# A change to a kernel

A Trainium2 kernel in raw Bass. Each change is traced through the code before it is run; then its result is given, and at the end why.

## The inputs

From the reference program:

~~~python
D_MODEL = 2048
BATCH = 1
SEQ = 256
DEPTH = 2
N_DIFF_HEADS = 4
DIFF_HEAD_DIM = 128
DIFF_V_DIM = 2 * DIFF_HEAD_DIM
N_DIFF_MAPS = 2 * N_DIFF_HEADS
Q_BLOCK = 128
N_RET_HEADS = 4
RET_KEY_DIM = 256
RET_V_DIM = 256
RET_CHUNK = 128
ROPE_BASE = 10000.0
NUM_BUCKETS = 32
MAX_DISTANCE = 128
POOL_WINDOWS = (2, 4, 8, 16)
N_POOL_GROUPS = 4
POOL_GROUP_DIM = D_MODEL // N_POOL_GROUPS
D_FF = 5632
CONV_WIDTH = 3
EPS = 1e-6
NEG_INF = -1e30
DIFF_QK_WIDTH = N_DIFF_HEADS * 2 * DIFF_HEAD_DIM
DIFF_V_WIDTH = N_DIFF_HEADS * DIFF_V_DIM
RET_QK_WIDTH = N_RET_HEADS * RET_KEY_DIM
RET_V_WIDTH = N_RET_HEADS * RET_V_DIM
IN_SPLITS = (DIFF_QK_WIDTH, DIFF_QK_WIDTH, DIFF_V_WIDTH,
             RET_QK_WIDTH, RET_QK_WIDTH, RET_V_WIDTH, RET_V_WIDTH)
IN_WIDTH = sum(IN_SPLITS)
MIX_WIDTH = DIFF_V_WIDTH + RET_V_WIDTH
N_PAR_LAYERS = (DEPTH + 1) // 2
N_POOL_LAYERS = DEPTH // 2
kernel_name = "hybrid_diffattn_retention_pool_convffn"
_drawn_inputs = setup_inputs
def setup_inputs(seed: int = 0) -> dict:
    key = jax.random.key(seed)
    ks = jax.random.split(key, 20)
    f32 = jnp.float32
    nrm = lambda k, shape, s: jax.random.normal(k, shape, f32) * s
    return {
        "x": nrm(ks[0], (BATCH, SEQ, D_MODEL), 1.0),
        "rel_bias": nrm(ks[1], (NUM_BUCKETS, N_DIFF_MAPS), 0.5),
        "mix_norm": 1.0 + nrm(ks[2], (DEPTH, D_MODEL), 0.02),
        "ffn_norm": 1.0 + nrm(ks[3], (DEPTH, D_MODEL), 0.02),
        "final_norm": 1.0 + nrm(ks[4], (D_MODEL,), 0.02),
        "w_in": nrm(ks[5], (N_PAR_LAYERS, D_MODEL, IN_WIDTH), D_MODEL ** -0.5),
        "w_out": nrm(ks[6], (N_PAR_LAYERS, MIX_WIDTH, D_MODEL), MIX_WIDTH ** -0.5),
        "lam_q1": nrm(ks[7], (N_PAR_LAYERS, DIFF_HEAD_DIM), 0.1),
        "lam_k1": nrm(ks[8], (N_PAR_LAYERS, DIFF_HEAD_DIM), 0.1),
        "lam_q2": nrm(ks[9], (N_PAR_LAYERS, DIFF_HEAD_DIM), 0.1),
        "lam_k2": nrm(ks[10], (N_PAR_LAYERS, DIFF_HEAD_DIM), 0.1),
        "diff_subln": 1.0 + nrm(ks[11], (N_PAR_LAYERS, DIFF_V_DIM), 0.02),
        "pool_w": nrm(ks[12], (N_POOL_LAYERS, N_POOL_GROUPS, POOL_GROUP_DIM, POOL_GROUP_DIM), POOL_GROUP_DIM ** -0.5),
        "pool_scale": 1.0 + nrm(ks[13], (N_POOL_LAYERS, D_MODEL), 0.02),
        "w_up": nrm(ks[14], (DEPTH, D_MODEL, 2 * D_FF), D_MODEL ** -0.5),
        "conv_w": nrm(ks[15], (DEPTH, CONV_WIDTH, 2 * D_FF), CONV_WIDTH ** -0.5),
        "conv_b": nrm(ks[16], (DEPTH, 2 * D_FF), 0.01),
        "w_down": nrm(ks[17], (DEPTH, D_FF, D_MODEL), D_FF ** -0.5),
    }
def setup_inputs(seed=0):
    import zlib
    import numpy as np
    out = dict(_drawn_inputs(seed))
    spreads = {}
    factors = {'ffn_norm': 3.319,
     'final_norm': 2.865,
     'lam_k1': 3.146,
     'lam_q2': 3.07,
     'diff_subln': 5.341,
     'pool_scale': 4.934,
     'conv_b': 6.905}
    for name, (base, spread) in spreads.items():
        noise = np.random.default_rng([zlib.crc32(name.encode()), seed]).standard_normal(out[name].shape)
        drawn = base * np.exp(spread * noise) if base else spread * noise
        out[name] = __import__('jax').numpy.asarray(drawn.astype(out[name].dtype))
    for name, factor in factors.items():
        out[name] = (out[name] * factor).astype(out[name].dtype)
    return out
~~~

## The kernel

This version passes the check below. Parts that the changes do not touch are left out, as marked.

~~~python
import math
from contextlib import ExitStack
import concourse.bass as bass
from concourse import mybir
ALU = mybir.AluOpType
ACT = mybir.ActivationFunctionType
AX = mybir.AxisListType
F32 = mybir.dt.float32
F32R = mybir.dt.float32r
P = 128
EPS = 1e-6
# ... lines 12 to 18 stand in the diff
    D, S = xT.shape
    DT = D // P
    DEPTH = w_up.shape[0]
    FF = w_down.shape[1]
    FT = FF // P
    COLS = KT * P
    PAIRS = FF // COLS
    DN_UNITS = FF // COLS
    DN_GROUPS = D // COLS
    UP_UNITS = D // COLS
    BD = rel_bias.shape[1]
# ... lines 30 to 37 left out
    HALF = COLS // 2
# ... lines 39 to 41 left out
    ACC_AT = {a[2]: i for i, a in enumerate(ACCS)}
# ... lines 43 to 49 left out
    U_POOL = U_DN[0] + DN_UNITS * DN_GROUPS
    U_UP[1] = U_POOL + 4
    U_DN[1] = U_UP[1] + 8 * PAIRS
    G_OUT = ACC_OUT[-1]
    G_UP = [G_OUT + 4, 0]
    G_DN = [G_UP[0] + 2 * PAIRS, 0]
    G_POOL = G_DN[0] + DN_GROUPS
    G_UP[1] = G_POOL + 4
    G_DN[1] = G_UP[1] + 2 * PAIRS
    DN_USES = [(DN_UNITS - s + RAW_SLOTS - 1) // RAW_SLOTS for s in range(RAW_SLOTS)]
# ... lines 60 to 79 left out
    TURN = 32
    NEAR = [P + w for w in POOL_WINDOWS]
    ctx = ExitStack()
    with ctx:
        mixer = ExitStack()
        def sb(name, shape, dt=F32, stack=ctx):
            return stack.enter_context(nc.sbuf_tensor(name, shape, dt))
# ... lines 87 to 89 left out
        hi = sb("hi", [P, KT, COLS], F32R)
        lo = sb("lo", [P, KT, COLS], F32R)
        sqacc = sb("sqacc", [P, 4, S])
        sqt = sb("sqt", [P, 4, S])
        rstd = sb("rstd", [P, S + 2])
        rms = sb("rms", [P, S + 2])
        gains = sb("gains", [P, 5, DT])
# ... lines 97 to 103 left out
        with mixer:
# ... lines 105 to 107 left out
            bias = sb("bias", [P, BD, S], stack=mixer)
# ... lines 109 to 143 left out
        ps = ctx.enter_context(nc.psum_tensor("ps", [P, 8, 512], F32))
        def sem(name):
            return ctx.enter_context(nc.semaphore(name))
# ... lines 147 to 149 left out
        g_in = sem("g_in")
# ... lines 151 to 154 left out
        lo_done = sem("lo_done")
        w_used = sem("w_used")
        evacuated = sem("evacuated")
        h_hi = sem("h_hi")
# ... lines 159 to 218 left out
        gated = sem("gated")
        act_hi = sem("act_hi")
        act_lo = sem("act_lo")
        z_ready = sem("z_ready")
        pooled_mm = sem("pooled_mm")
        weighted = sem("weighted")
        x_rows = sem("x_rows")
        x_there = [sem(f"x_there{i}") for i in range(4)]
        tail_mm = sem("tail_mm")
# ... lines 228 to 233 stand in the diff
        rstd_mm = sem("rstd_mm")
        rstd_copied = sem("rstd_copied")
        scaler = sem("scaler")
        columns_mm = sem("columns_mm")
        columns_out = sem("columns_out")
        out_ready = sem("out_ready")
        out_pool = sem("out_pool")
        out_done = sem("out_done")
        turned_u = sqt[:, :, :].rearrange("p q e -> p (q e)")
# ... lines 243 to 249 left out
        hi_9, lo_9 = h[:, 0:KT, :], h[:, KT:2 * KT, :]
        x_turned_rows = yv[:, :, :].rearrange("p q e -> p (q e)")
        x_tok = x[:, 12:16, :].rearrange("p q e -> p (q e)")
        y_tok = u[:, :, :].rearrange("p (t k) s -> p t (k s)", t=2)
        LAST_BANK = 4 - 4 * ((G_DN[1] + 3) % 2)
        token = [slice(t * P, (t + 1) * P) for t in range(2)]
        RSTD_BANKS = ((5 - LAST_BANK, 3 + LAST_BANK),
                      (2 + LAST_BANK, 4 - LAST_BANK))
        rstd_b = rstd[:, 0:S]
        rstd_2 = rstd_b.unsqueeze(1).to_broadcast([P, 2, S])
        rstd_4 = rstd_b.unsqueeze(1).to_broadcast([P, 4, S])
        def acc_banks(i):
            return ps[:, 2 * (i % 2):2 * (i % 2) + 2, :]
        def by_block(view):
            return view.rearrange("p t (b s) -> p t b s", b=2)
        def mirrored(view):
            return by_block(view)[:, :, :, ::-1]
# ... lines 267 to 269 left out
        def wide_bank(G):
            return 4 - 4 * (G % 2)
        def x_piece(n, kt):
            return x_in[n] if kt == KT - 1 else x_tile[3 * n + kt]
# ... lines 274 to 277 left out
        def _(sp):
# ... lines 279 to 331 left out
            def move_mixed(g):
                sp.wait_ge(m_turned, g + 1)
                for b in range(4):
                    for q in range(4):
                        sp.dma_start(quads_m[q * TURN:(q + 1) * TURN, b * S:(b + 1) * S],
                                     turned_m[b * TURN:(b + 1) * TURN, q * S:(q + 1) * S]).then_inc(m_in[b], 16)
            wout = tiles(w_out[0])
            for n in range(16):
# ... lines 340 to 343 left out
                unit(wout, 4 * (n % 4), slice(g * COLS, (g + 1) * COLS), U_OUT + n, n % 4, KT * (U_OUT + n - 3))
            for l in range(DEPTH):
                if l == 1:
                    for g in range(4):
                        unit(tiles(pool_w[0, g]), 0, slice(0, COLS), U_POOL + g, g, free_at(U_POOL, g))
# ... lines 349 to 351 left out
                def up_units(i):
                    for gt in range(2):
                        for j in range(UP_UNITS):
                            n = U_UP[l] + 4 * gt + j
                            unit(wup, KT * j, bass.ds(i * COLS + gt * FF, COLS), n, j, i * (8 * KT) + KT * (n - 3))
                up_units(0)
                sp.wait_ge(evacuated, G_UP[l] + 1)
                for b in range(4):
                    for q in range(4):
                        sp.dma_start(quads_v[q * TURN:(q + 1) * TURN, b * S:(b + 1) * S],
                                     turned_v[b * TURN:(b + 1) * TURN, q * S:(q + 1) * S]).then_inc(v_there[b], 16)
                with sp.Fori(1, PAIRS) as i:
                    up_units(i)
                def down_unit(g, j):
                    unit(wdn, KT * j, bass.ds(g * COLS, COLS), U_DN[l], j % 4,
                         g * (DN_UNITS * KT) + free_at(U_DN[l], j))
                if l == 1:
                    for g in range(2):
                        for j in range(DN_UNITS):
                            down_unit(g, j)
                            if g == 1 and j == 4:
                                sp.wait_ge(x_rows, 1)
                                for b in range(4):
                                    for q in range(4):
                                        sp.dma_start(x_tok[b * TURN:(b + 1) * TURN, q * S:(q + 1) * S],
                                                     x_turned_rows[q * TURN:(q + 1) * TURN, b * S:(b + 1) * S]
                                                     ).then_inc(x_there[b], 16)
                with sp.Fori(2 * l, DN_GROUPS) as g:
                    for j in range(DN_UNITS):
                        down_unit(g, j)
            out_k = outT.rearrange("(k p) s -> p k s", p=P)
# ... lines 383 to 399 stand in the diff
                for kt in range(KT):
                    pe.wait_ge(lo_done, base + KT * n + kt + 1)
                    if ready is not None:
                        ready(kt)
                    mv = moving(kt)
                    def wide(m):
                        pe.matmul(ps[:, bank + m, :], hi[:, kt, m * P:(m + 1) * P], mv, start=first and kt == 0,
                                  stop=False, skip_group_check=True)
                    def narrow(m):
                        return pe.matmul(ps[:, bank + m, S:2 * S], lo[:, kt, m * P:(m + 1) * P], mv[:, 0:S],
                                         start=False, stop=last and kt == KT - 1, skip_group_check=True)
                    if in_rows is None or kt in in_rows:
                        for row in (0, 2):
                            wide(row)
                            wide(row + 1)
                            narrow(row)
                            mm = narrow(row + 1)
                    else:
                        for m in range(4):
                            wide(m)
                            mm = narrow(m)
                    mm.then_inc(w_used, 1)
# ... lines 422 to 445 stand in the diff
                    mm = pe.matmul(ps[:, bank, t:t + 1], sqacc[:, 0, token[t]], ones[:, 0:1], start=t == 0, stop=True,
                                   skip_group_check=True)
                mm.then_inc(base_mm, 1)
            def spread_rstd(t, banks):
                pe.wait_ge(token_rstd, t + 1)
                for b in banks:
                    pe.matmul(ps[:, b, 0:P], rms[:, 2 + t:3 + t].to_broadcast([P, P]), ident[:, :], start=True,
                              stop=True, skip_group_check=True).then_inc(rstd_mm, 1)
            def turn_back(t, bank):
                pe.wait_ge(scaler, t + 1)
                for m in range(4):
                    mm = pe.matmul(ps[:, bank + t, m * P:(m + 1) * P], y_tok[:, t, m * P:(m + 1) * P], yv[:, t, 0:P],
                                   start=m == 0, stop=True, skip_group_check=True)
                mm.then_inc(columns_mm, 1)
            def half_unit(n, acc, first, last, j):
                for kt in range(KT):
                    pe.wait_ge(lo_done, KT * n + kt + 1)
                    for a in range(2):
                        mv = h[:, 8 * j + 2 * kt + a, :]
                        for m in range(2):
                            c = slice(a * HALF + m * P, a * HALF + (m + 1) * P)
                            pe.matmul(acc[:, m, :], hi[:, kt, c], mv, start=first and kt == 0 and a == 0, stop=False,
                                      skip_group_check=True)
                        for m in range(2):
                            c = slice(a * HALF + m * P, a * HALF + (m + 1) * P)
                            mm = pe.matmul(acc[:, m, S:2 * S], lo[:, kt, c], mv[:, 0:S], start=False,
                                           stop=last and kt == KT - 1 and a == 1, skip_group_check=True)
                    mm.then_inc(w_used, 1)
            def first_unit(n, acc):
                for kt in range(KT):
                    t = KT * n + kt
                    pe.wait_ge(hi_done, t + 1)
                    pe.wait_ge(h_hi, t + 1)
                    for b in range(2):
                        pe.matmul(acc[:, b, :], h[:, t, b * P:(b + 1) * P], hi[:, kt, :], start=t == 0, stop=False,
                                  skip_group_check=True)
                    pe.wait_ge(lo_done, t + 1)
                    for b in range(2):
                        pe.matmul(acc[:, b, :], h[:, t, b * P:(b + 1) * P], lo[:, kt, :], start=False, stop=False,
                                  skip_group_check=True)
                    pe.wait_ge(h_lo, t + 1)
                    for b in range(2):
                        mm = pe.matmul(acc[:, b, :], h[:, t, S + b * P:S + (b + 1) * P], hi[:, kt, :], start=False,
                                       stop=n == 3 and kt == KT - 1, skip_group_check=True)
                    mm.then_inc(w_used, 1)
            def token_unit(n, acc, first, last, j, ready=None, src=h, base=0):
                for kt in range(KT):
# ... lines 493 to 495 left out
                    for t in range(2):
                        xh = src[:, KT * j + kt, t * P:(t + 1) * P]
                        xl = src[:, KT * j + kt, S + t * P:S + (t + 1) * P]
                        pe.matmul(acc[:, t, :], xh, hi[:, kt, :], start=first and kt == 0, stop=False,
                                  skip_group_check=True)
                        pe.matmul(acc[:, t, :], xh, lo[:, kt, :], start=False, stop=False, skip_group_check=True)
                        mm = pe.matmul(acc[:, t, :], xl, hi[:, kt, :], start=False, stop=last and kt == KT - 1,
                                       skip_group_check=True)
                    mm.then_inc(w_used, 1)
            def sum_squares(n, bank):
                pe.wait_ge(sq_added, SQ_BASE[n + 1])
                if n != 2:
                    mm = pe.matmul(ps[:, bank, 0:S], ones[:, :], sqacc[:, 0, :], start=True, stop=True,
                                   skip_group_check=True)
                if n in (0, 2):
                    for t in range(2):
                        mm = pe.matmul(ps[:, bank, S + t:S + t + 1], sqacc[:, 0, t * P:(t + 1) * P], ones[:, 0:1],
                                       start=n == 2 and t == 0, stop=True, skip_group_check=True)
                mm.then_inc(norm_sum, 1)
            def scores(a):
# ... lines 516 to 523 left out
                for m in range(2):
                    t = 2 * (a % 2) + m
                    pe.matmul(ps[:, 4 + m, 0:S], q[:, t, P:2 * P], k[:, t, :], start=True, stop=True,
                              skip_group_check=True)
                    mm = pe.matmul(ps[:, 4 + m, S:S + P], q[:, t, 0:P], k[:, t, 0:P], start=False, stop=True,
                                   skip_group_check=True)
                mm.then_inc(score_mm, 1)
            def turn(a):
# ... lines 532 to 534 left out
                for c in range(3):
                    mm = pe.matmul(ps[:, 6, c * P:(c + 1) * P], am[:, c * P:(c + 1) * P], flip[:, :], start=c == 0,
                                   stop=True, skip_group_check=True)
                mm.then_inc(turned, 1)
            def attend(a):
# ... lines 540 to 544 left out
                for t in range(2):
                    c = slice((a % 2) * HEAD_V + t * P, (a % 2) * HEAD_V + (t + 1) * P)
                    o = ps[:, 7, t * S:(t + 1) * S]
                    pe.matmul(o[:, 0:P], v[:, 0, c], amT[:, 2 * P:3 * P], start=t == 0, stop=True,
                              skip_group_check=True)
                    pe.matmul(o[:, P:2 * P], v[:, 0, c], amT[:, 0:P], start=False, stop=False, skip_group_check=True)
                    mm = pe.matmul(o[:, P:2 * P], v[:, 1, c], amT[:, P:2 * P], start=False, stop=True,
                                   skip_group_check=True)
                mm.then_inc(head_mm, 1)
            def head_squares(n):
# ... lines 555 to 559 left out
                pe.matmul(ps[:, 6, 0:S], ones[:, :], sqo[:, 0, :], start=True, stop=True,
                          skip_group_check=True).then_inc(ssq_mm, 1)
            def ret_scores(r):
# ... lines 563 to 568 left out
                for t in range(2):
                    i = 2 * (r % 2) + t
                    pe.matmul(ps[:, 4, 0:S], k[:, i, 0:P], q[:, i, :], start=t == 0, stop=t == 1,
                              skip_group_check=True)
                    mm = pe.matmul(ps[:, 4, S:S + P], k[:, i, P:2 * P], q[:, i, P:2 * P], start=False, stop=t == 1,
                                   skip_group_check=True)
# ... lines 575 to 631 left out
            for g in range(4):
                G = G_OUT + g
# ... lines 634 to 646 left out
            for l in range(DEPTH):
                if l == 1:
                    def pool_tokens(g):
# ... lines 650 to 653 left out
                        for m in range(4):
# ... lines 655 to 658 left out
                            mm = pe.matmul(out[:, P:2 * P], z[:, 1, c], pool_m[:, g, S:S + P], start=False, stop=True,
                                           skip_group_check=True)
# ... lines 661 to 676 left out
                def up(i, first):
                    for gt in range(2):
                        G = G_UP[l] + gt
# ... lines 680 to 693 left out
                for g in range(DN_GROUPS):
                    G = G_DN[l] + g
# ... lines 696 to 711 left out
        def _(sc_e):
            a_ = nc.scalar
# ... lines 714 to 721 left out
            def h_one(g, m, gain):
                t = g * 4 + m
                a_.activation(h[:, t, 0:S], x[:, t, :], ACT.Copy, scale=gains[:, gain, t:t + 1]).then_inc(h_hi, 1)
# ... lines 725 to 746 left out
            def root(n, bank):
                sc_e.wait_ge(norm_sum, n + 1)
                w = NORM_COLS[n]
                a_.activation(rms[:, w], ps[:, bank, w], ACT.Sqrt, scale=1.0 / D, bias=eps[:, :]).then_inc(rms_done, 1)
            def exps(a):
                sc_e.wait_ge(negmaxed, a + 1)
                for b, cols in enumerate((slice(0, S), slice(S, S + P))):
                    for m in range(2):
                        i = 2 * b + m
                        a_.activation(sc[:, m, cols], sc[:, m, cols], ACT.Exp, bias=negmx[:, i:i + 1],
                                      accum_out=den[:, i:i + 1]).then_inc(exped, 1)
            def keep_turned(a):
# ... lines 759 to 761 left out
                a_.activation(amT[:, :], ps[:, 6, 0:384], ACT.Copy).then_inc(turned_sb, 1)
            def keep_head(n):
# ... lines 764 to 767 left out
                a_.activation(heads[:, 2 * i:2 * i + 2, :], ps[:, 7, :].rearrange("p (t s) -> p t s", t=2),
# ... lines 769 to 771 left out
                a_.activation(sqo[:, :, :], ps[:, 7, :].rearrange("p (t s) -> p t s", t=2),
                              ACT.Square).then_inc(head_kept, 1)
            def head_root(lo_h, hi_h):
                sc_e.wait_ge(ssq_kept, hi_h)
                c = slice(lo_h % 4, lo_h % 4 + hi_h - lo_h)
                a_.activation(ssq[:, c, :], ssq[:, c, :], ACT.Sqrt, scale=1.0 / HEAD_V, bias=eps[:, :]).then_inc(head_rms, 1)
            def first_half_in(i):
                _, _, n, units = ACCS[i]
                sc_e.wait_ge(w_used, KT * (n + units))
                a_.activation(acc_out(i), acc_banks(i)[:, :, 0:S], ACT.Copy).then_inc(half_in, 1)
            def ret_gate(g):
                sc_e.wait_ge(evacuated, G_OUT - 1 + g)
                a_.activation(gate[:, 4 * g:4 * g + 4, :], gate[:, 4 * g:4 * g + 4, :], ACT.Silu).then_inc(gated_r, 1)
            def mixed_hi(n):
                sc_e.wait_ge(mix_f32, 2 * (n + 1))
                a_.activation(mixed[:, 2 * n:2 * n + 2, 0:S], mt[:, :, :], ACT.Copy).then_inc(mix_hi, 1)
            sc_e.dma_start(gains[:, :, :], norm_g).then_inc(g_in, 16)
            sc_e.dma_start(x[:, 1], xT.rearrange("(k p) s -> p k s", p=P)[:, 1]).then_inc(x_piece(0, 1), 16)
            sc_e.wait_ge(setup, 2)
            a_.activation(spare[:, :], eps[:, :], ACT.Copy)
            for n in range(2):
# ... lines 793 to 807 stand in the diff
                    h_one(n, kt, 0)
                    sc_e.wait_ge(w_piece(n, kt), 16)
                    sc_e.wait_ge(w_used, KT * (n - 1) + kt + 1)
                    a_.activation(hi[:, kt, :], raw[:, n, kt, :], ACT.Copy).then_inc(hi_done, 1)
            def beside_hi(n):
                def between(kt):
                    for i, (_, high, _) in enumerate(HEAD_MIX):
                        if 4 * n + kt == high:
                            mixed_hi(i)
                    if n == 33 and kt == 2:
# ... lines 818 to 824 left out
                    if n in (8, 33, 54):
                        a_.activation(spare[:, :], eps[:, :], ACT.Exp if n == 8 else ACT.Sqrt if n == 33 else ACT.Silu)
                    if n == 9:
                        sc_e.wait_ge(lam_sum, 1)
                        a_.activation(lamp[:, 2:4], ps[:, 5, 0:2], ACT.Exp).then_inc(lam_exp, 1)
# ... lines 830 to 833 left out
            for n in range(4, U_OUT):
# ... lines 835 to 841 left out
                if n == 7:
                    root(0, 7)
                    sc_e.wait_ge(strip_mm, 1)
                    a_.activation(strip, ps[0:BD, 4, 0:SPAN], ACT.Copy).then_inc(strip_sb, 1)
                    sc_e.wait_ge(strip_sb, 1)
                    sc_e.dma_start(scratch, strip).then_inc(strip_out, 16)
                if n == 9:
                    sc_e.wait_ge(strip_out, 16)
                    sc_e.dma_start(bias[:, :, :], bass.AP(scratch.tensor, 0, [[1, P], [SPAN, BD], [1, S]])
# ... lines 851 to 888 left out
            def conv0(q, i, l, gt, ms=range(4)):
                y = yg if gt else yv
                sc_e.wait_ge(u_ready, q + 1)
                for m in ms:
                    t = i * 4 + gt * FT + m
                    a_.activation(y[:, m, :], u[:, m, :], ACT.Identity, scale=cw[:, l, bass.ds(t, 1), 2],
                                  bias=cw[:, l, bass.ds(t, 1), 3]).then_inc(y0, 1)
# ... lines 896 to 912 left out
            for l in range(DEPTH):
                if l == 1:
                    def project_out(g, ts=range(2)):
# ... lines 916 to 918 left out
                        for t in ts:
                            a_.activation(z_of[g][:, t, :], ps[:, POOL_BANKS[g] + t, :], ACT.Copy,
                                          scale=rstd[:, S + t:S + t + 1]).then_inc(z_ready, 1)
# ... lines 922 to 1014 left out
                def weigh(kt, g):
                    t = 4 * g - 4 + kt
                    sc_e.wait_ge(sq_ready, 4 * 4 + g)
                    a_.activation(x[:, t, :], x[:, t, :], ACT.Copy, scale=gains[:, 4, t:t + 1]).then_inc(weighted, 1)
                for g in range(1, DN_GROUPS):
                    for j in range(DN_UNITS):
                        s = j % 4
                        between = None
                        if j == 6 and l == 0:
                            between = lambda kt: h_one(g - 1, kt, 2)
                        if j == 7 and l == 0 and g == 3:
                            a_.activation(spare[:, :], eps[:, :], ACT.Sqrt)
# ... lines 1027 to 1029 left out
                        if l == 1 and g == 3 and j >= DN_UNITS - 2:
                            sc_e.wait_ge(raw_full[s], uses)
                            for kt in range(KT):
                                if j == DN_UNITS - 1:
                                    sc_e.wait_ge(w_used, g * (DN_UNITS * KT) + KT * (U_DN[1] + j - 2) + kt + 1)
                                a_.activation((hi if j == DN_UNITS - 1 else hi_9)[:, kt, :], raw[:, s, kt, :],
                                              ACT.Copy).then_inc(hi_done, 1)
                            continue
                        w_hi(U_DN[l] + j, g * (DN_UNITS * KT), s, uses, between)
                        if j == 5:
                            sc_e.wait_ge(evacuated, g + G_DN[l])
                            square(2 * l + 2, g - 1)
            a_.activation(spare[:, :], eps[:, :], ACT.Sqrt)
            def token_root(t):
                sc_e.wait_ge(rows_added, t + 1)
                a_.activation(sqt[:, 2 * t:2 * t + 2, :].rearrange("p k s -> p (k s)"), y_tok[:, t, :], ACT.Square,
                              accum_out=rms[:, 6 + t:7 + t]).then_inc(rows_squared, 1)
                sc_e.wait_ge(rows_squared, t + 1)
                sc_e.wait_ge(base_ready, 1)
                a_.activation(rms[:, t:t + 1], rms[:, 6 + t:7 + t], ACT.Sqrt, scale=1.0 / D,
                              bias=rms[:, 4 + t:5 + t]).then_inc(token_rms, 1)
            def copy_rstd(t):
                sc_e.wait_ge(rstd_mm, (1, 3)[t])
                bank = RSTD_BANKS[t][1]
                a_.activation(rstd[:, token[t]], ps[:, bank, 0:P], ACT.Copy).then_inc(rstd_copied, 1)
            def weigh_columns():
                sc_e.wait_ge(columns_mm, 2)
# ... lines 1057 to 1065 stand in the diff
            sc_e.dma_start(outT.rearrange("(k p) s -> p k s", p=P)[:, 12:16, token[1]], yg[:, :, token[1]]).then_inc(out_done, 16)
        @block.vector
        def _(ve):
            def w_lo(n, base, slot, kts=range(KT), between=None):
                for kt in kts:
                    ve.wait_ge(hi_done, base + KT * n + kt + 1)
                    ve.tensor_tensor(lo[:, kt, :], raw[:, slot, kt, :], hi[:, kt, :].bitcast(F32),
                                     ALU.subtract).then_inc(lo_done, 1)
                    if between is not None:
                        between(kt)
            def add_squares(n, g):
# ... lines 1077 to 1079 left out
                ve.tensor_tensor(sqacc[:, :, :], sqacc[:, :, :], sqt[:, :, :], ALU.add).then_inc(sq_added, 1)
            def fold_squares(n):
                ve.wait_ge(sq_added, SQ_BASE[n] + SQ_GROUPS[n] - 1)
                ve.tensor_tensor(sqacc[:, 0:2, :], sqacc[:, 0:2, :], sqacc[:, 2:4, :], ALU.add).then_inc(sq_added, 1)
                ve.wait_ge(sq_added, SQ_BASE[n] + SQ_GROUPS[n])
                ve.tensor_tensor(sqacc[:, 0, :], sqacc[:, 0, :], sqacc[:, 1, :], ALU.add).then_inc(sq_added, 1)
            def fold_last(step):
                if step == 0:
                    ve.wait_ge(sq_ready, 4 * 3)
                    ve.tensor_tensor(sqt[:, 0:2, :], sqt[:, 0:2, :], sqt[:, 2:4, :], ALU.add).then_inc(sq_added, 1)
                if step == 1:
                    ve.wait_ge(sq_added, SQ_BASE[3] - 2)
                    ve.tensor_tensor(sqt[:, 0, :], sqt[:, 0, :], sqt[:, 1, :], ALU.add).then_inc(sq_added, 1)
                if step == 2:
                    ve.wait_ge(sq_added, SQ_BASE[3] - 1)
                    ve.tensor_tensor(sqacc[:, 0, :], sqacc[:, 0, :], sqt[:, 0, :], ALU.add).then_inc(sq_added, 1)
            def h_lo_group(n, g, gain, ms=range(4)):
                for m in ms:
                    t = 4 * g + m
                    ve.wait_ge(h_hi, H_BASE[n] + t + 1)
                    ve.scalar_tensor_tensor(h[:, t, S:2 * S], x[:, t, :], gains[:, gain, t:t + 1],
                                            h[:, t, 0:S].bitcast(F32), ALU.mult, ALU.subtract).then_inc(h_lo, 1)
            def invert(n, kt=None):
                w = NORM_COLS[n]
                if kt is None:
# ... lines 1105 to 1112 left out
            def take_out(i):
                G, t, n, units = ACCS[i]
                acc = acc_banks(i)
                kind = GROUPS[G][1]
                if kind == "t":
                    ve.wait_ge(w_used, KT * (n + units))
                    for t in range(2):
                        last = ve.tensor_scalar(vb[G // 3 % 2][:, t, :], acc[:, t, :], rstd[:, S + t:S + t + 1], None, ALU.mult)
# ... lines 1121 to 1130 left out
            def turn_first_rows():
                ve.wait_ge(w_used, KT * 4)
                rows = acc_banks(0).rearrange("p t (m q f) -> p q (t m) f", m=4, q=4)
                ve.transpose(turned_f.rearrange("p (q k s) -> p q k s", q=4, k=8), rows).then_inc(first_turned, 1)
            def turn_rows(G):
                ve.wait_ge(w_used, KT * (4 * G + 4))
                rows = acc_banks(ACC_AT[4 * G]).rearrange("p t (m q f) -> p q (t m) f", m=4, q=4)
# ... lines 1138 to 1197 left out
            def mix_attn(n):
# ... lines 1199 to 1203 left out
                for t in range(2):
                    ve.scalar_tensor_tensor(mt[:, t, :], heads[:, 2 * n + t, :], sub[:, t:t + 1], ssq[:, n, :],
                                            ALU.mult, ALU.mult).then_inc(mix_f32, 1)
            def norm_ret(n):
                ve.wait_ge(head_rstd, 2 * (n + 1))
                hs = heads[:, 2 * (n - 4):2 * (n - 4) + 2, :]
                r = ssq[:, n - 4, :].unsqueeze(1).to_broadcast([P, 2, S])
                ve.tensor_tensor(hs, hs, r, ALU.mult).then_inc(ret_normed, 1)
            def mix_ret(n):
# ... lines 1213 to 1216 left out
                ve.tensor_tensor(mt[:, :, :], heads[:, 2 * i:2 * i + 2, :], gate[:, 2 * i:2 * i + 2, :],
                                 ALU.mult).then_inc(mix_f32, 2)
# ... lines 1219 to 1223 left out
            def decay_scores(r):
# ... lines 1225 to 1229 left out
                ve.tensor_tensor(sc[:, 0, 0:S], ps[:, 4, 0:S], dec[:, r, :], ALU.mult).then_inc(decayed, 1)
                ve.tensor_tensor(sc[:, 0, S:S + P], ps[:, 4, S:S + P], dec[:, r, 0:P], ALU.mult).then_inc(decayed, 1)
            def turn_mixed(g):
                ve.wait_ge(w_used, KT * (U_OUT + 4 * (g + 1)))
                b = wide_bank(G_OUT + g)
                rows = ps[:, b:b + 2, :].rearrange("p t (m q f) -> p q (t m) f", m=4, q=4)
                ve.transpose(turned_m.rearrange("p (q k s) -> p q k s", q=4, k=8), rows).then_inc(m_turned, 1)
            def add_turned_mixed(g, t):
                for q in range(4):
                    ve.wait_ge(m_in[q], 64 * (g + 1))
                quads = quads_m.rearrange("p (b t m s) -> p t m b s", b=4, t=2, m=4)[:, t]
                xs = x[:, 4 * g:4 * g + 4, t * P:(t + 1) * P].rearrange("p m (b s) -> p m b s", b=4)
                ve.tensor_tensor(xs, quads, xs, ALU.add).then_inc(evacuated if t else m_first, 1)
            def add_mixed(g):
                ve.wait_ge(w_used, KT * (U_OUT + 4 * (g + 1)))
                b, xs = wide_bank(G_OUT + g), x[:, 4 * g:4 * g + 4, :]
                ve.tensor_tensor(xs, ps[:, b:b + 4, 0:S], xs, ALU.add).then_inc(x_half, 1)
                ve.wait_ge(x_half, 1)
                ve.tensor_tensor(xs, ps[:, b:b + 4, S:2 * S], xs, ALU.add).then_inc(evacuated, 1)
# ... lines 1249 to 1254 stand in the diff
                    h_lo_group(0, n, 0, [kt])
            def beside_lo(n):
                def between(kt):
                    if n == 5 and kt == 2:
                        add_squares(0, 1)
                    if n == 6 and kt == 0:
                        add_squares(0, 2)
                    if n == 6 and kt == 2:
                        add_squares(0, 3)
                    if n == 8:
# ... lines 1265 to 1281 left out
            for n in range(4, U_OUT):
# ... lines 1283 to 1287 left out
                if n == 5:
                    ve.wait_ge(c_in, 16 * N_CONST)
                    ve.tensor_tensor(lamp[:, 0:2], lamv[:, 0:2], lamv[:, 2:4], ALU.mult).then_inc(lam_prod, 1)
                    ve.tensor_scalar(sub[:, :], sub[:, :], 1.0 - LAM_INIT, None, ALU.mult).then_inc(setup, 1)
# ... lines 1292 to 1355 left out
            def turn_first(l):
# ... lines 1357 to 1360 left out
                rows = ps[:, b:b + 2, :].rearrange("p t (m q f) -> p q (t m) f", m=4, q=4)
# ... lines 1362 to 1373 left out
            def turn_up(unit_end, Gp):
                ve.wait_ge(w_used, unit_end)
                b = wide_bank(Gp)
                rows = ps[:, b:b + 2, :].rearrange("p t (m q f) -> p q (t m) f", m=4, q=4)
# ... lines 1378 to 1410 left out
            def turn_down(l, g, step):
                ve.wait_ge(w_used, KT * (U_DN[l] + DN_UNITS * (g + 1)))
                b, tok, feat = wide_bank(G_DN[l] + g), step // 4 * TURN, step % 4 * TURN
                rows = ps[tok:tok + TURN, b:b + 2, :].rearrange("p t (m f) -> p t m f", m=4)[:, :, :, feat:feat + TURN]
                cols = u[feat:feat + TURN, :, :].rearrange("p m (t s) -> p t m s", t=2)[:, :, :, tok:tok + TURN]
                ve.transpose(cols, rows).then_inc(x_turned, 1)
            def add_turned(l, g):
                xs = x[:, 4 * g:4 * g + 4, :]
                ve.wait_ge(x_turned, 16 * (3 * l + g + 1))
                ve.tensor_tensor(xs, u[:, :, :], xs, ALU.add).then_inc(evacuated, 1)
            def add_down(l, g):
                ve.wait_ge(w_used, KT * (U_DN[l] + DN_UNITS * (g + 1)))
                b, xs = wide_bank(G_DN[l] + g), x[:, 4 * g:4 * g + 4, :]
# ... lines 1424 to 1426 left out
            for l in range(DEPTH):
                if l == 1:
                    def pool_out(g):
                        ve.wait_ge(pooled_mm, g + 1)
                        b = POOL_BANKS[g]
                        for m in range(4):
                            t = 4 * g + m
                            last = ve.scalar_tensor_tensor(x[:, t, :], ps[:, b + m // 2, (m % 2) * S:(m % 2 + 1) * S],
# ... lines 1435 to 1508 left out
                for j in range(DN_UNITS):
                    w_lo(U_DN[l] + j, 0, j % 4)
                    if j == 0:
                        turn_up(KT * U_DN[l], G_DN[l] - 1)
# ... lines 1513 to 1525 left out
                for g in range(1, DN_GROUPS):
                    for j in range(DN_UNITS):
# ... lines 1528 to 1532 left out
                        if l == 1 and g == 3 and j == DN_UNITS - 2:
                            for kt in range(KT):
                                ve.wait_ge(hi_done, KT * (U_DN[1] + DN_UNITS * g + j) + kt + 1)
                                ve.tensor_tensor(lo_9[:, kt, :], raw[:, j % 4, kt, :], hi_9[:, kt, :].bitcast(F32),
                                                 ALU.subtract).then_inc(lo_done, 1)
                        else:
                            w_lo(U_DN[l] + DN_UNITS * g + j, 0, j % 4, between=between)
                        if j == 4:
                            add_turned(l, g - 1)
                        if j == 8 and g > 1:
                            add_squares(2 * l + 2, g - 1)
                        if j == 9 and g == 3:
                            fold_squares(2 * l + 2)
# ... lines 1546 to 1571 stand in the diff
                ve.tensor_tensor(yg[:, :, token[0]], cols, gains[:, 4, 12:16].unsqueeze(2).to_broadcast([P, 4, P]),
                                 ALU.mult).then_inc(columns_out, 1)
            ve.wait_ge(base_mm, 1)
            ve.tensor_scalar(rms[:, 4:6], ps[:, wide_bank(G_DN[1] + 4), 0:2], 1.0 / D, EPS, ALU.mult, ALU.add
                             ).then_inc(base_ready, 1)
            for b in range(4):
                ve.wait_ge(x_there[b], 64)
# ... lines 1579 to 1589 stand in the diff
            g_ = nc.gpsimd
            rot_n = [0]
            def rotate(buf, i):
                t1, t2 = buf[:, 2 * i, :], buf[:, 2 * i + 1, :]
                def mark(ins):
                    ins.then_inc(rotA, 1)
                    rot_n[0] += 1
                if rot_n[0]:
                    pool_e.wait_ge(rotated, rot_n[0])
                g_.tensor_tensor(rot[:, 0, :], t1, cos[:, :], ALU.mult)
                g_.tensor_tensor(rot[:, 1, :], t2, sin[:, :], ALU.mult)
                g_.tensor_tensor(rot[:, 2, :], t1, sin[:, :], ALU.mult)
                mark(g_.tensor_tensor(t2, t2, cos[:, :], ALU.mult))
                pool_e.wait_ge(rotA, rot_n[0])
                g_.tensor_tensor(t1, rot[:, 0, :], rot[:, 1, :], ALU.subtract)
                g_.tensor_tensor(t2, rot[:, 2, :], t2, ALU.add).then_inc(rotated, 1)
            pool_e.wait_ge(table_in, 16 * N_TABLE)
            for part in range(2):
                pool_e.wait_ge(evacuated, 10 + 5 * part + 2)
                rotate(qb[part], 0)
                rotate(qb[part], 1)
                pool_e.wait_ge(evacuated, 10 + 5 * part + 4)
                rotate(kb[part], 0)
                rotate(kb[part], 1)
            pool_e.wait_ge(weighted, 12)
            for t in range(2):
                pool_e.wait_ge(rstd_copied, t + 1)
                g_.tensor_tensor(x[:, 8:12, token[t]], x[:, 8:12, token[t]],
                                 rstd[:, token[t]].unsqueeze(1).to_broadcast([P, 4, P]), ALU.mult).then_inc(out_pool, 1)
# ... lines 1619 to 1651 left out
    S = a["x"].shape[1]
# ... lines 1653 to 1688 left out
~~~

## The check

Each version is built for the chip and then run in the instruction-level simulator with its race detector on. The run must end, and the outputs must be finite and agree with the reference within bounds. A version can fail by a data race, a semaphore race, a deadlock, NaN or inf, wrong values, a read of memory that it has not written, or a refusal by the build. The simulator fills memory that was never written with NaN and refuses most reads of bytes that still belong to an earlier tile.

## Change 1, to the kernel above

~~~diff
--- before.py
+++ after.py
@@ -12,7 +12,7 @@
 LAM_INIT = 0.8 - 0.6 * math.exp(-0.3 * 0)
 POOL_WINDOWS = (2, 4, 8, 16)
 RAW_SLOTS = 4
-WARM_UP = 8
+WARM_UP = 7
 KT = 4
 def trunk_kernel(nc, xT, rel_bias, norm_g, w_in, w_out, lam, subln, pool_w, pool_scale,
                  w_up, conv, w_down, bucket_onehot, rot_cos, rot_sin, decay, pool_matrix, ident_in, flip_in, outT):
@@ -228,6 +228,7 @@
         base_mm = sem("base_mm")
         base_ready = sem("base_ready")
         rows_added = sem("rows_added")
+        part_added = sem("part_added")
         rows_squared = sem("rows_squared")
         token_rms = sem("token_rms")
         token_rstd = sem("token_rstd")
@@ -383,17 +384,23 @@
             def rows_out_of(t, g):
                 src = yg[:, :, token[t]] if g == 3 else x[:, 4 * g:4 * g + 4, token[t]]
                 sp.dma_start(out_k[:, 4 * g:4 * g + 4, token[t]], src).then_inc(out_done, 16)
-            for t in range(2):
-                sp.wait_ge(out_ready, 2 * t + 1)
-                rows_out_of(t, 0)
-                sp.wait_ge(out_ready, 2 * t + 2)
-                rows_out_of(t, 1)
-                sp.wait_ge(out_pool, t + 1)
-                rows_out_of(t, 2)
-                if not t:
-                    sp.wait_ge(columns_out, 1)
-                    rows_out_of(0, 3)
-            sp.wait_ge(out_done, 16 * 8)
+            sp.wait_ge(out_ready, 1)
+            rows_out_of(0, 0)
+            sp.wait_ge(out_pool, 1)
+            rows_out_of(0, 2)
+            sp.wait_ge(out_ready, 2)
+            rows_out_of(0, 1)
+            sp.wait_ge(columns_out, 1)
+            rows_out_of(0, 3)
+            for part in range(2):
+                sp.wait_ge(out_ready, 3 + part)
+                sp.dma_start(out_k[:, 2 * part:2 * part + 2, token[1]], x[:, 2 * part:2 * part + 2, token[1]]
+                             ).then_inc(out_done, 16)
+            sp.wait_ge(out_ready, 5)
+            rows_out_of(1, 1)
+            sp.wait_ge(out_pool, 2)
+            rows_out_of(1, 2)
+            sp.wait_ge(out_done, 16 * 9)
         @block.tensor
         def _(pe):
             def wide_unit(n, base, bank, first, last, moving, ready=None, in_rows=None):
@@ -422,24 +429,31 @@
             def opening(j):
                 return (0, 3) if j == 0 else ()
             def last_units(n, acc, bank):
+                def products(t, j, kt, cols, out, opened=True):
+                    k = KT * (DN_UNITS - 2 + j) + kt
+                    w_high, w_low = (hi if j else hi_9)[:, kt, cols], (lo if j else lo_9)[:, kt, cols]
+                    xh, xl = act[:, k, t * P:(t + 1) * P], act[:, k, S + t * P:S + (t + 1) * P]
+                    last = j == 1 and kt == KT - 1
+                    pe.matmul(out, xh, w_high, start=not opened, stop=False, skip_group_check=True)
+                    pe.matmul(out, xh, w_low, start=False, stop=False, skip_group_check=True)
+                    return pe.matmul(out, xl, w_high, start=False, stop=last, skip_group_check=True)
                 pe.wait_ge(evacuated, G_DN[1] + 3)
-                for t in range(2):
-                    for j in range(2):
-                        for kt in range(KT):
-                            if not t:
-                                pe.wait_ge(lo_done, KT * (n + j) + kt + 1)
-                            k = KT * (DN_UNITS - 2 + j) + kt
-                            w_high, w_low = (hi if j else hi_9)[:, kt, :], (lo if j else lo_9)[:, kt, :]
-                            xh, xl = act[:, k, t * P:(t + 1) * P], act[:, k, S + t * P:S + (t + 1) * P]
-                            pe.matmul(acc[:, t, :], xh, w_high, start=False, stop=False, skip_group_check=True)
-                            pe.matmul(acc[:, t, :], xh, w_low, start=False, stop=False, skip_group_check=True)
-                            mm = pe.matmul(acc[:, t, :], xl, w_high, start=False, stop=j == 1 and kt == KT - 1,
-                                           skip_group_check=True)
-                        if not t and not j:
-                            base_sums(bank)
-                        if t and not j:
-                            spread_rstd(0, RSTD_BANKS[0][1:])
-                    mm.then_inc(tail_mm, 1)
+                for j in range(2):
+                    for kt in range(KT):
+                        pe.wait_ge(lo_done, KT * (n + j) + kt + 1)
+                        mm = products(0, j, kt, slice(0, COLS), acc[:, 0, :])
+                    if not j:
+                        base_sums(bank)
+                mm.then_inc(tail_mm, 1)
+                for kt in range(KT):
+                    products(1, 0, kt, slice(0, COLS), acc[:, 1, :])
+                spread_rstd(0, RSTD_BANKS[0][1:])
+                for kt in range(KT):
+                    mm = products(1, 1, kt, slice(0, HALF), acc[:, 1, 0:HALF])
+                mm.then_inc(tail_mm, 1)
+                for kt in range(KT):
+                    mm = products(1, 1, kt, slice(HALF, COLS), ps[:, bank + 3, 0:HALF], kt > 0)
+                mm.then_inc(tail_mm, 1)
             def base_sums(bank):
                 pe.wait_ge(sq_added, SQ_BASE[5])
                 for t in range(2):
@@ -793,15 +807,14 @@
                 for kt in range(KT):
                     if n or kt:
                         sc_e.wait_ge(x_piece(n, kt), 16)
+                        if not n and kt == 1:
+                            sc_e.wait_ge(g_in, 16)
+                            sc_e.wait_ge(h_hi, 1)
                         h_one(n, kt, 0)
                     sc_e.wait_ge(w_piece(n, kt), 16)
                     if n:
                         sc_e.wait_ge(w_used, kt + 1)
                     a_.activation(hi[:, kt, :], raw[:, n, kt, :], ACT.Copy).then_inc(hi_done, 1)
-                    if not n and not kt:
-                        sc_e.wait_ge(g_in, 16)
-                        sc_e.wait_ge(x_piece(n, kt), 16)
-                        h_one(n, kt, 0)
             for n in range(2, 4):
                 sc_e.wait_ge(x_in[n], 16)
                 for kt in range(KT):
@@ -1057,9 +1070,17 @@
                 for m in range(4):
                     a_.activation(yg[:, m, token[1]], ps[:, wide_bank(G_DN[1] + 4) + 3, m * P:(m + 1) * P], ACT.Copy,
                                   scale=gains[:, 4, 12 + m:13 + m]).then_inc(columns_out, 1)
+            def token_root_by_parts():
+                for part in range(2):
+                    sc_e.wait_ge(rows_added, 2 + part)
+                    a_.activation(sqt[:, 2 + part, :], y_tok[:, 1, part * HALF:(part + 1) * HALF], ACT.Square,
+                                  accum_out=rms[:, 7 + part:8 + part]).then_inc(rows_squared, 1)
+                sc_e.wait_ge(rows_squared, 3)
+                sc_e.wait_ge(base_ready, 2)
+                a_.activation(rms[:, 1:2], rms[:, 8:9], ACT.Sqrt, scale=1.0 / D, bias=rms[:, 9:10]).then_inc(token_rms, 1)
             token_root(0)
             copy_rstd(0)
-            token_root(1)
+            token_root_by_parts()
             copy_rstd(1)
             weigh_columns()
             sc_e.wait_ge(columns_out, 5)
@@ -1249,6 +1270,9 @@
             ve.memset(ones[:, :], 1.0).then_inc(setup, 1)
             ve.memset(eps[:, :], EPS).then_inc(setup, 1)
             ve.memset(relb[NB:NB + 1, :], 1.0).then_inc(setup, 1)
+            ve.wait_ge(g_in, 16)
+            ve.wait_ge(x_piece(0, 0), 16)
+            ve.tensor_scalar(h[:, 0, 0:S], x[:, 0, :], gains[:, 0, 0:1], None, ALU.mult).then_inc(h_hi, 1)
             for n in range(4):
                 for kt in range(KT):
                     w_lo(n, 0, n, [kt])
@@ -1546,26 +1570,42 @@
                         if l == 1 and g == 1 and j == 0:
                             ve.transpose(x_turned_rows.rearrange("p (b k c) -> p b k c", b=4, k=8),
                                          x[:, 12:16, :].rearrange("p m (t b s) -> p b (m t) s", t=2, b=4)).then_inc(x_rows, 1)
+            def old_rows(t):
+                return x_tok.rearrange("p (q m t c) -> p t q m c", q=4, m=4, t=2)[:, t]
+            def by_quads(view):
+                return view.rearrange("p (m q c) -> p q m c", q=4, c=TURN)
             def add_rows(t):
                 ve.wait_ge(tail_mm, t + 1)
-                rows = ps[:, wide_bank(G_DN[1] + 3) + t, :].rearrange("p (m q c) -> p q m c", m=4, q=4)
-                old = x_tok.rearrange("p (q m t c) -> p t q m c", q=4, m=4, t=2)[:, t]
-                ve.tensor_tensor(y_tok[:, t, :].rearrange("p (m q c) -> p q m c", m=4, q=4), rows, old,
+                rows = by_quads(ps[:, wide_bank(G_DN[1] + 3) + t, :])
+                added = ve.tensor_tensor(by_quads(y_tok[:, t, :])[:, :, 0:2] if t else by_quads(y_tok[:, t, :]),
+                                         rows[:, :, 0:2] if t else rows, old_rows(t)[:, :, 0:2] if t else old_rows(t), ALU.add)
+                added.then_inc(rows_added, 1)
+                if t:
+                    ve.tensor_tensor(by_quads(y_tok[:, 1, :])[:, :, 2:4], rows[:, :, 2:4], old_rows(1)[:, :, 2:4],
+                                     ALU.add).then_inc(part_added, 1)
+            def add_last_part():
+                ve.wait_ge(tail_mm, 3)
+                ve.wait_ge(part_added, 1)
+                ve.tensor_tensor(y_tok[:, 1, HALF:COLS], ps[:, wide_bank(G_DN[1] + 4) + 3, 0:HALF], y_tok[:, 1, HALF:COLS],
                                  ALU.add).then_inc(rows_added, 1)
+            def first_part_base():
+                ve.wait_ge(rows_squared, 2)
+                ve.scalar_tensor_tensor(rms[:, 9:10], rms[:, 7:8], 1.0 / D, rms[:, 5:6], ALU.mult, ALU.add
+                                        ).then_inc(base_ready, 1)
             def token_inverse(t):
                 ve.wait_ge(token_rms, t + 1)
                 ve.reciprocal(rms[:, 2 + t:3 + t], rms[:, t:t + 1]).then_inc(token_rstd, 1)
                 ve.wait_ge(token_rstd, t + 1)
                 ve.tensor_scalar(yv[:, t, 0:P], ident[:, :], rms[:, 2 + t:3 + t], None, ALU.mult).then_inc(scaler, 1)
-            def scale_columns(t, g):
+            def scale_columns(t, g, ms=slice(0, 4)):
                 if t:
                     ve.wait_ge(rstd_mm, 2)
                 else:
                     ve.wait_ge(rstd_copied, 1)
                 ve.wait_ge(weighted, 12)
                 r = ps[:, RSTD_BANKS[1][0], 0:P] if t else rstd[:, token[0]]
-                xs = x[:, 4 * g:4 * g + 4, token[t]]
-                ve.tensor_tensor(xs, r.unsqueeze(1).to_broadcast([P, 4, P]), xs, ALU.mult).then_inc(out_ready, 1)
+                xs = x[:, 4 * g:4 * g + 4, token[t]][:, ms]
+                ve.tensor_tensor(xs, r.unsqueeze(1).to_broadcast([P, ms.stop - ms.start, P]), xs, ALU.mult).then_inc(out_ready, 1)
             def weigh_first_columns():
                 ve.wait_ge(columns_mm, 1)
                 cols = ps[:, wide_bank(G_DN[1] + 4) + 2, :].rearrange("p (m s) -> p m s", m=4)
@@ -1579,11 +1619,14 @@
             add_rows(0)
             token_inverse(0)
             scale_columns(0, 0)
+            add_rows(1)
             scale_columns(0, 1)
-            add_rows(1)
+            first_part_base()
+            add_last_part()
             weigh_first_columns()
             token_inverse(1)
-            scale_columns(1, 0)
+            scale_columns(1, 0, slice(0, 2))
+            scale_columns(1, 0, slice(2, 4))
             scale_columns(1, 1)
         @block.gpsimd
         def _(pool_e):
~~~

### Trace

1. Inventory, in diff order.
   - `WARM_UP` goes from 8 to 7.
   - New semaphore `part_added`.
   - SP output stores are reordered. Token 1 group 0 is split in two, and the final wait is 16 * 9.
   - PE `last_units` is rewritten. Token 1's last unit is split by column half, with the second half in `ps[:, bank + 3, 0:HALF]` and a third `tail_mm`.
   - ACT no longer makes `h[:, 0]`; waits move to kt == 1.
   - ACT gains `token_root_by_parts` (`rms` 7, 8, 9, `sqt` 2 and 3).
   - VE makes `h[:, 0, 0:S]` after the memsets.
   - VE helpers `add_rows`, `add_last_part`, `first_part_base` and `scale_columns` change.
   - The VE tail order changes.

2. `WARM_UP`. Its use is in left-out lines. Nothing printed depends on its count.

3. The start. VE waits `g_in` 16 and `x_piece(0, 0)` = `x_tile[0]` 16, so both inputs of `tensor_scalar` are written. Its output is `h[:, 0, 0:S]`, the same bytes as `h_one(0, 0, 0)`, with the same gain `gains[:, 0, 0:1]`. Can two engines' increments of `h_hi` be confused? ACT at n=0, kt=1 does `sc_e.wait_ge(h_hi, 1)` before its first `h_one`, so value 1 is always VE's and value 2 always ACT's. VE's own `h_lo_group(0, 0, 0, [0])` waits `h_hi` 1 before reading the bytes back. PE's `first_unit` waits `h_hi` t+1 as before.

4. Can the start deadlock? ACT issues the gains DMA before its `wait_ge(setup, 2)`, and VE's memsets that feed `setup` precede its new waits. ACT's kt=0 trip needs only `w_piece(0, 0)` and makes hi; VE then makes lo. The issue line of `x_tile[0]` on SP is left out, but no printed line makes it wait for VE. Also, `h` is read with `.bitcast(F32)` and VE already writes F32R `lo`, so the output kind is one VE handles.

5. PE numbers. PAIRS = 5632/512 = 11, KT = 4, COLS = 512, HALF = 256 = S. Call L the last group's wide bank and O = 4 - L the other. VE reads the base sums in `wide_bank(G_DN[1] + 4)` = O, so `bank` should be O; the call is left out, but `base_sums(bank)` and VE's read pair that way. Then `bank + 3` is O+3, the bank `add_last_part` reads.

6. Sums. Token 0 does j=0 (4 kt) and j=1 (4 kt) into `acc[:, 0, :]`, all `start=False`, with `lo_done` waited each trip. Token 1 does j=0 on all 512 columns, then j=1 on columns 0:256, into `acc[:, 1]`. The final four kt on columns 256:512 go to O+3: kt=0 passes `opened=False`, so `start=True`; kt=1..3 pass True and accumulate. Every product of `xh*w_high`, `xh*w_low`, `xl*w_high` appears once for each column. The start clears only bank O+3, by the Trainium skill's PSUM page, so L+1 keeps its bits. `mm` is the last matmul each time; matmuls complete in order.

7. Is O+3 free? `pe.wait_ge(evacuated, G_DN[1] + 3)` stands before everything, after group 2 was evacuated; layer 1's down groups 0 to 2 read `b:b+2`. Later `turn_back(1, ...)` writes O+3 with `start` on m=0, but waits `scaler` 2, which comes from `token_inverse(1)`, after `token_rms` 2, hence after `rows_added` 3, the completion of `add_last_part`. The reuse is ordered.

8. Could banks collide across engines? With `tail_mm` 2, VE reads L+1 in `add_rows(1)` while PE writes O+3. ACT's `copy_rstd(0)` reads `RSTD_BANKS[0][1]` = L+3. While VE reads O+3, PE may run `turn_back(0)` into O+2, the bank `weigh_first_columns` reads. `spread_rstd(1)` targets L+2 and O and needs `token_rstd` 2. None meets.

9. VE `add_rows(1)`. `by_quads` gives m over blocks of 128 columns, so m 0:2 is columns 0:256 (`rows_added` 2) and 2:4 is 256:512 (`part_added` 1). The second reads L+1 columns holding everything but j=1, whose last write preceded `tail_mm` 2. `add_last_part` waits `tail_mm` 3 and `part_added` 1, then adds O+3 to `y_tok[:, 1, 256:512]`. The same-engine read-back has its semaphore, and only one input is PSUM. These second-half columns never get `stop=True`, but `skip_group_check` is set and `add_mixed` likewise reads columns written only by `wide`, whose stop is False; a stop has no hardware effect by the skill's PSUM page.

10. ACT parts. Part 0 waits `rows_added` 2 and squares columns 0:256 into `rms` 7, `rows_squared` 2, while VE may be writing columns 256:512: disjoint. Part 1 waits 3, writes `rms` 8, `rows_squared` 3. VE `first_part_base` computes rms9 = rms7/D + rms5, and rms5 is base/D + EPS. The root takes rms8/D + rms9, which is the full mean plus EPS. ACT waits its own `rows_squared` 3 and `base_ready` 2. VE's read of its own rms5 is ordered through ACT's `base_ready` 1 wait in `token_root(0)` and `rows_squared` 2. `rms` has 258 columns, so column 9 exists.

11. Circular waits in the tail. VE: `add_rows(0)` (tail 1), `token_inverse(0)` (ACT root, base 1), `scale_columns(0, 0)` (`rstd_copied` 1, which needs PE's spread, which needs `token_rstd` 1), `add_rows(1)` (tail 2, PE past the spread), `scale_columns(0, 1)`, `first_part_base` (`rows_squared` 2 from rows 2), `add_last_part` (tail 3, which PE reaches with no wait), `weigh_first_columns` (`columns_mm` 1 from scaler 1). Then ACT gets rows 3 and `base_ready` 2, so `token_rms` becomes 2. No cycle.

12. Outputs. `out_ready` values: 1 is (0,0), 2 is (0,1), 3 and 4 are tiles 0:2 and 2:4 of (1,0), 5 is (1,1). SP waits 1, 2, 3, 4, 5 for exactly those stores, `out_pool` 1 and 2 for group 2. Does 16 * 9 agree? SP issues 4 + 2 + 1 + 1 = 8, and ACT's `yg` store makes 9. The `ms` slice widths and the broadcast `[P, 2, P]` match.

13. Remaining neighbours. `part_added` is incremented once. Its cost is one semaphore; the total is not printed in full. `scale_columns(0, 1)` touches x 4:8, unread by `add_rows(1)`, which uses x 12:16.

14. Weighing. The riskiest new access is the split accumulator in O+3, read by VE and rewritten by `turn_back(1)`. `tail_mm` 3 closes the read and the `rows_added` 3 to `scaler` 2 chain closes the rewrite. Most suspicions tested close on a printed line; the residue includes the left-out call of `last_units`, the left-out issue line of `x_tile[0]` on SP and the warm-up use. The forecast is a pass.

Verdict before the run: it passes the check (chance of passing: 86 in 100).

### Result

The version passed the check.

## Why change 1 passed

A near version failed with a data race:

~~~text
PsumBankConflict: PSUM bank conflict (core 0): DVE READ(ps) and the earlier PE WRITE(ps) both use PSUM bank 1, partitions 0-31, and nothing orders them: the earlier instruction is PE instruction #8467 and engine DVE is only synchronized with PE instructions through #8455.
Prior Instruction I-7195 :  PE Matmult out=[dt.float32@ps_set+768:[[4096, 128], [1, 256]]] in=[dt.float32r@hi_set+1792:[[2048, 128], [1, 256]], dt.float32r@act_set+22400:[[22528, 128], [1, 128]]] start_tensor_calc=False stop_tensor_calc=True tile_size=(128, 128) tile_position=(0, 0)  update:S[tail_mm]++1
[cut]
~~~

From that version to this one (the hunks that bear on the fault; one other is left out):

~~~diff
--- before.py
+++ after.py
@@ -429,10 +430,10 @@
                 return (0, 3) if j == 0 else ()
             def last_units(n, acc, bank):
-                def products(t, j, kt, cols):
+                def products(t, j, kt, cols, out, opened=True):
                     k = KT * (DN_UNITS - 2 + j) + kt
                     w_high, w_low = (hi if j else hi_9)[:, kt, cols], (lo if j else lo_9)[:, kt, cols]
                     xh, xl = act[:, k, t * P:(t + 1) * P], act[:, k, S + t * P:S + (t + 1) * P]
-                    out, last = acc[:, t, cols], j == 1 and kt == KT - 1
-                    pe.matmul(out, xh, w_high, start=False, stop=False, skip_group_check=True)
+                    last = j == 1 and kt == KT - 1
+                    pe.matmul(out, xh, w_high, start=not opened, stop=False, skip_group_check=True)
                     pe.matmul(out, xh, w_low, start=False, stop=False, skip_group_check=True)
                     return pe.matmul(out, xl, w_high, start=False, stop=last, skip_group_check=True)
@@ -441,15 +442,17 @@
                     for kt in range(KT):
                         pe.wait_ge(lo_done, KT * (n + j) + kt + 1)
-                        mm = products(0, j, kt, slice(0, COLS))
+                        mm = products(0, j, kt, slice(0, COLS), acc[:, 0, :])
                     if not j:
                         base_sums(bank)
                 mm.then_inc(tail_mm, 1)
                 for kt in range(KT):
-                    products(1, 0, kt, slice(0, COLS))
+                    products(1, 0, kt, slice(0, COLS), acc[:, 1, :])
                 spread_rstd(0, RSTD_BANKS[0][1:])
-                for part in range(2):
-                    for kt in range(KT):
-                        mm = products(1, 1, kt, slice(part * HALF, (part + 1) * HALF))
-                    mm.then_inc(tail_mm, 1)
+                for kt in range(KT):
+                    mm = products(1, 1, kt, slice(0, HALF), acc[:, 1, 0:HALF])
+                mm.then_inc(tail_mm, 1)
+                for kt in range(KT):
+                    mm = products(1, 1, kt, slice(HALF, COLS), ps[:, bank + 3, 0:HALF], kt > 0)
+                mm.then_inc(tail_mm, 1)
             def base_sums(bank):
                 pe.wait_ge(sq_added, SQ_BASE[5])
@@ -1568,10 +1571,21 @@
                             ve.transpose(x_turned_rows.rearrange("p (b k c) -> p b k c", b=4, k=8),
                                          x[:, 12:16, :].rearrange("p m (t b s) -> p b (m t) s", t=2, b=4)).then_inc(x_rows, 1)
-            def add_rows(t, part=None):
-                ve.wait_ge(tail_mm, t + 1 if part is None else 2 + part)
-                ms = slice(0, 4) if part is None else slice(2 * part, 2 * part + 2)
-                rows = ps[:, wide_bank(G_DN[1] + 3) + t, :].rearrange("p (m q c) -> p q m c", m=4, q=4)[:, :, ms]
-                old = x_tok.rearrange("p (q m t c) -> p t q m c", q=4, m=4, t=2)[:, t, :, ms]
-                ve.tensor_tensor(y_tok[:, t, :].rearrange("p (m q c) -> p q m c", m=4, q=4)[:, :, ms], rows, old,
+            def old_rows(t):
+                return x_tok.rearrange("p (q m t c) -> p t q m c", q=4, m=4, t=2)[:, t]
+            def by_quads(view):
+                return view.rearrange("p (m q c) -> p q m c", q=4, c=TURN)
+            def add_rows(t):
+                ve.wait_ge(tail_mm, t + 1)
+                rows = by_quads(ps[:, wide_bank(G_DN[1] + 3) + t, :])
+                added = ve.tensor_tensor(by_quads(y_tok[:, t, :])[:, :, 0:2] if t else by_quads(y_tok[:, t, :]),
+                                         rows[:, :, 0:2] if t else rows, old_rows(t)[:, :, 0:2] if t else old_rows(t), ALU.add)
+                added.then_inc(rows_added, 1)
+                if t:
+                    ve.tensor_tensor(by_quads(y_tok[:, 1, :])[:, :, 2:4], rows[:, :, 2:4], old_rows(1)[:, :, 2:4],
+                                     ALU.add).then_inc(part_added, 1)
+            def add_last_part():
+                ve.wait_ge(tail_mm, 3)
+                ve.wait_ge(part_added, 1)
+                ve.tensor_tensor(y_tok[:, 1, HALF:COLS], ps[:, wide_bank(G_DN[1] + 4) + 3, 0:HALF], y_tok[:, 1, HALF:COLS],
                                  ALU.add).then_inc(rows_added, 1)
             def first_part_base():
@@ -1606,8 +1620,8 @@
             token_inverse(0)
             scale_columns(0, 0)
-            add_rows(1, 0)
+            add_rows(1)
             scale_columns(0, 1)
             first_part_base()
-            add_rows(1, 1)
+            add_last_part()
             weigh_first_columns()
             token_inverse(1)
~~~

The place most likely to break was the overlap of the last matmuls of token 1 with VE's early read of token 1's sums. VE now starts `add_rows(1)` after `tail_mm` 2, while PE still has the products for columns 256:512 to issue with no wait between.

What keeps it right is the output of those products: `mm = products(1, 1, kt, slice(HALF, COLS), ps[:, bank + 3, 0:HALF], kt > 0)`. They go to another bank, so PE writes nothing more to the bank that VE reads. `not opened` gives `start=True` at kt 0, which opens that bank freshly, and `add_last_part` reads it only after `ve.wait_ge(tail_mm, 3)`.

The near version kept both halves in `acc[:, t, cols]`. Its `add_rows(1, 0)` read half the bank while PE wrote the other half. The message names this: PE's write at `ps_set+768`, which is 512 + 256, bank 1 and its second half, against a DVE read of bank 1, with DVE synchronized only through #8455 and the write being #8467. The 12 instructions between are the 4 × 3 matmuls of the last part.

The rule is in the message and in the Trainium skill's PSUM page: two engines must not use one bank and quadrant at once, even at disjoint columns.

The trace in hindsight. The forecast was right. Steps 6 to 8 decided it: the last half goes to its own bank, a `start` there leaves the open sums alone, and VE's early read meets no PE write.

Step 9 says "These second-half columns never get `stop=True`", and that holds: in `last_units`, columns 256:512 of token 1's bank receive only the j=0 products, whose stop is False.

Steps 2, 5 and 7 rested partly on left-out lines: the use of `WARM_UP`, the call of `last_units` and what used the extra bank before. The pass settles those for the simulator; the chip was not run.

To carry over. When a change lets VectorE read part of a PSUM accumulator before TensorE has finished the rest, check that the remaining matmuls write a different bank (or quadrant), since disjoint columns of one bank still conflict.
